# Transformer layer with dilated attention, gated linear recurrence, output projection and norm

A Trainium2 kernel in Tile, and a series of changes to it. Each change is traced through the code, then its result is given.

The first phase forms the attention rows with a seven-product block scheme on fp32 operands split into `F32R` high and low parts, applies rotary factors, and writes queries, keys, values and gates to DRAM scratch. The second phase projects the recurrence heads into `proj` banks, processes them in 128-token blocks in `ps_h` banks, and between blocks lets `take` advance the attention generator, which scores at dilations 16, 4 and 1 into `att` banks. A last phase transposes `y_d`, multiplies by `w_out`, adds the residual and normalizes each 128-row block. Pools hand out slots per tag, dependencies between accesses of a tile by different engines become semaphore waits, and `after` adds edges that keep accumulation groups of one bank in order.

## The kernel

This version passes the check below.

~~~python
from contextlib import ExitStack
import numpy as np
import concourse.bacc as bacc
import concourse.bass as bass
import concourse.tile as tile
from concourse import mybir
from concourse._compat import with_exitstack
from concourse.bass_utils import run_bass_kernel_spmd
F32 = mybir.dt.float32
F32R = mybir.dt.float32r
I32 = mybir.dt.int32
U8 = mybir.dt.uint8
AF = mybir.ActivationFunctionType
ALU = mybir.AluOpType
AX = mybir.AxisListType
PSUM = bass.MemoryType.PSUM
DRAM = bass.MemoryType.DRAM
S = 4096
D = 1024
NB = 32
KT = 8
NH = 8
EPS = 1e-6
NEG = -1e30
TWO_PI = 6.283185307179586
C1 = 6.28125
C2 = float(np.float32(1.9353071795e-03))
C3 = TWO_PI - C1 - C2
MAGIC = 12582912.0
BIG = 1.0e19
ORDER = ["A0", "A1", "A2", "A3", "H0", "H1", "H2", "H3"]
def cols(t, r, d, j, n, p=slice(None)):
    return t[p].rearrange("p (g r u) -> p r g u", r=d, u=8)[:, r, 16 * j : 16 * (j + n)]
@with_exitstack
def layer(ctx: ExitStack, tc: tile.TileContext, x, xT, xP, pos, w_in, w_out, nw, anw, hnw, lbraw, fnw,
          ident_in, mask_in, trih_in, invf_in, out):
    nc = tc.nc
    V, A, G, T = nc.vector, nc.scalar, nc.gpsimd, nc.tensor
    dma = nc.sync.dma_start
    const = ctx.enter_context(tc.tile_pool(name="const", bufs=1))
    dram = ctx.enter_context(tc.tile_pool(name="scratch", bufs=1, space=DRAM))
    qk_d = [dram.tile([128, 4, S], F32, name=f"qk_d{p}") for p in range(4)]
    v_d = [dram.tile([S, 2, 128], F32, name=f"v_d{p}") for p in range(4)]
    xh_d = [dram.tile([4, 128, 1024], F32, name=f"xh_d{t}") for t in range(NB // 2)]
    sg_d = dram.tile([S, 512], F32, name="sg_d")
    y_d = dram.tile([S, D], F32, name="y_d")
    ml_d = dram.tile([NH, 2, 2, S], F32, name="ml_d")
    omlb_d = dram.tile([1, 512], F32, name="omlb_d")
    rstd_d = dram.tile([1, S], F32, name="rstd_d")
    ident = const.tile([128, 128], F32, name="ident")
    mask = const.tile([128, 3, 256], F32, name="mask")
    caus = const.tile([128, 128], U8, name="caus")
    nwt = const.tile([128, KT], F32, name="nwt")
    nnwt = const.tile([128, KT], F32, name="nnwt")
    mid = ExitStack()
    wp = mid.enter_context(tc.tile_pool(name="wp", bufs=8))
    xp = mid.enter_context(tc.tile_pool(name="xp", bufs=2))
    one = ExitStack()
    p1p = one.enter_context(tc.tile_pool(name="p1p", bufs=2))
    ssq = p1p.tile([128, NB], F32, name="ssq", bufs=1)
    rstd = p1p.tile([128, NB], F32, name="rstd", bufs=1)
    rcos = p1p.tile([128, NB, 16], F32, name="rcos", bufs=1)
    rsin = p1p.tile([128, NB, 16], F32, name="rsin", bufs=1)
    rstdn = const.tile([128, NB], F32, name="rstdn")
    dma(nwt, nw)
    V.tensor_scalar(nnwt, nwt, -1.0, None, op0=ALU.mult)
    def rotary_tables():
        su = p1p.tile([128, 2, 512], F32, name="C", bufs=3).rearrange("p g c -> p (g c)")
        ang, kk, wrap = (su[:, 256 * i : 256 * (i + 1)].rearrange("p (b e) -> p b e", e=8) for i in range(3))
        pf, inv, pt = su[:, 768 : 768 + NB], su[:, 800:808], su[:, 832 : 832 + NB].bitcast(I32)
        dma(pt, pos)
        dma(inv, invf_in)
        V.tensor_copy(pf, pt)
        V.tensor_tensor(ang, pf.unsqueeze(2).to_broadcast([128, NB, 8]), inv.unsqueeze(1).to_broadcast([128, NB, 8]),
                        op=ALU.mult)
        V.tensor_scalar(kk, ang, 1.0 / TWO_PI, MAGIC, op0=ALU.mult, op1=ALU.add)
        V.tensor_scalar(kk, kk, MAGIC, None, op0=ALU.subtract)
        for c in (C1, C2, C3):
            V.scalar_tensor_tensor(ang, kk, -c, ang, op0=ALU.mult, op1=ALU.add)
        lim = 3.1415925
        V.tensor_scalar(kk, ang, TWO_PI / 4, None, op0=ALU.add)
        V.tensor_scalar(wrap, kk, TWO_PI / 2, -TWO_PI, op0=ALU.is_gt, op1=ALU.mult)
        V.tensor_tensor(kk, kk, wrap, op=ALU.add)
        for t in (ang, kk):
            V.tensor_scalar(t, t, lim, -lim, op0=ALU.min, op1=ALU.max)
        A.activation(rsin[:, :, 8:16], ang, AF.Sin)
        V.tensor_scalar(rsin[:, :, 0:8], rsin[:, :, 8:16], -1.0, None, op0=ALU.mult)
        for n in range(2):
            A.activation(rcos[:, :, 8 * n : 8 * n + 8], kk, AF.Sin)
    def constants():
        trih = p1p.tile([128, 128], F32, name="trih", tag="gvA", bufs=1)
        for t, src in ((ident, ident_in), (mask, mask_in), (trih, trih_in)):
            dma(t, src)
        V.tensor_scalar(caus, trih, 0.0, None, op0=ALU.is_gt)
    def lower_bounds():
        lb = p1p.tile([4, 2, 128], F32, name="lb", tag="sg")
        mx = p1p.tile([4, 128], F32, name="lbm", bufs=1)
        dma(lb, lbraw.rearrange("t (h e) -> h t e", h=4))
        V.tensor_max(mx, lb[:, 0], lb[:, 1])
        for t in range(2):
            V.tensor_sub(lb[:, t], lb[:, t], mx)
        A.activation(lb, lb, AF.Exp)
        V.tensor_add(mx, lb[:, 0], lb[:, 1])
        V.reciprocal(mx, mx)
        V.tensor_mul(mx, mx, lb[:, 1])
        dma(omlb_d.rearrange("o (h e) -> (o h) e", h=4), mx)
    def rsqrt(pool, u, n, scale, eps, tag):
        m = pool.tile([128, n], F32, name=tag + "m")
        V.tensor_scalar(m, u, scale, eps, op0=ALU.mult, op1=ALU.add)
        r = pool.tile([128, n], F32, name=tag + "r")
        A.activation(r, m, AF.Ln)
        A.activation(r, r, AF.Exp, scale=-0.5)
        q = pool.tile([128, n], F32, name=tag + "q")
        V.tensor_mul(q, r, r)
        V.tensor_mul(q, q, m)
        V.tensor_scalar(q, q, -0.5, 1.5, op0=ALU.mult, op1=ALU.add)
        V.tensor_mul(r, r, q)
        return r
    def after(i, j):
        tc.add_manual_dep(i.ins, j.ins.name, mybir.DependencyInfo(mybir.DependencyClass.NoSync, mybir.DependencyReason.DATA),
                          reason="order of accumulation groups in a bank")
    def fetch_w(g, k, rp, tag, bufs):
        raw = rp.tile([128, 512], F32, name=tag, bufs=bufs)
        dma(raw, w_in[g, k])
        return raw
    def load_w(g, raws=()):
        for k in range(KT):
            raw = raws[k] if k < len(raws) else fetch_w(g, k, xp, "raw", 3)
            hi = wp.tile([128, 512], F32R, name="whi", bufs=8)
            lo = wp.tile([128, 512], F32R, name="wlo", bufs=8)
            for c, s in ((slice(0, 128), nnwt), (slice(128, 512), nwt)):
                A.activation(hi[:, c], raw[:, c], AF.Copy, scale=s[:, k : k + 1])
                V.scalar_tensor_tensor(lo[:, c], raw[:, c], s[:, k : k + 1], hi[:, c].bitcast(F32),
                                       op0=ALU.mult, op1=ALU.subtract)
            yield hi, lo
    def split_tile(src, lo_eng, pool, tag, bufs):
        t = pool.tile([128, 1024], F32R, name=tag, bufs=bufs)
        hi, lo = t[:, 0:512], t[:, 512:1024]
        A.activation(hi, src, AF.Copy)
        lo_eng.tensor_tensor(lo, src, hi.bitcast(F32), op=ALU.subtract)
        return t
    def parts(t):
        return t[:, 0:512], t[:, 512:1024]
    def project(X, W):
        ps = ps_t.tile([128, 512], F32, name="att")
        for k in range(KT):
            hi, lo = X[k // 4]
            c = slice((k % 4) * 128, (k % 4 + 1) * 128)
            whi, wlo = W[k]
            T.matmul(ps, hi[:, c], whi, start=(k == 0), stop=False)
            T.matmul(ps, hi[:, c], wlo, start=False, stop=False)
            T.matmul(ps, lo[:, c], whi, start=False, stop=(k == KT - 1))
        return ps
    def load_pair(t, g):
        res = []
        with tc.high_priority():
            for q in range(4):
                if g == 4:
                    raw = xp.tile([128, 512], F32, name="raw", bufs=3)
                    dma(raw, xP[t, :, q * 512 : (q + 1) * 512])
                    xs = split_tile(raw, G, xp, "xs", 5)
                    dma(xh_d[t][q], xs.bitcast(F32))
                else:
                    xs = xp.tile([128, 1024], F32R, name="xs", bufs=5)
                    dma(xs.bitcast(F32), xh_d[t][q])
                res.append(parts(xs))
        return res
    def accumulate(groups):
        first = None
        for k in range(KT):
            for g, (o, pairs) in enumerate(groups):
                for n, (l, r) in enumerate(pairs(k)):
                    m = T.matmul(o, l, r, start=first is None, stop=(k == KT - 1 and g == len(groups) - 1 and n == 2))
                    if first is None:
                        first = m
                    elif k == 0 and n == 0:
                        after(m, first)
    def project_T(X, W):
        ps = ps_p.tile([128, 512], F32, name="proj")
        def pairs(c):
            def f(k):
                xs = slice(k % 2 * 256, k % 2 * 256 + 256)
                (xh, xl), (wh, wl) = X[k // 2], W[k]
                return (wh[:, c], xh[:, xs]), (wh[:, c], xl[:, xs]), (wl[:, c], xh[:, xs])
            return f
        accumulate([(ps[:, 256 * n : 256 * (n + 1)], pairs(slice(128 * n, 128 * (n + 1)))) for n in range(2)])
        return ps
    def project_N(X, W):
        ps = ps_p.tile([128, 512], F32, name="proj")
        def pairs(n):
            def f(k):
                a = k % 2 * 256 + n * 128
                xs, c = slice(a, a + 128), slice(256, 512)
                (xh, xl), (wh, wl) = X[k // 2], W[k]
                return (xh[:, xs], wh[:, c]), (xh[:, xs], wl[:, c]), (xl[:, xs], wh[:, c])
            return f
        accumulate([(ps[:, 256 * n : 256 * (n + 1)], pairs(n)) for n in range(2)])
        return ps
    def row_stats(t):
        s2 = p1p.tile([128, 2, 2], F32, name="s2")
        for i in range(2):
            for h in range(2):
                xr = xp.tile([128, 512], F32, name="raw", bufs=3)
                dma(xr, x[(2 * t + i) * 128 : (2 * t + i + 1) * 128, h * 512 : (h + 1) * 512])
                A.activation(xr, xr, AF.Square, accum_out=s2[:, i, h : h + 1])
        V.tensor_add(ssq[:, 2 * t : 2 * t + 2], s2[:, :, 0], s2[:, :, 1])
        r = rsqrt(p1p, ssq[:, 2 * t : 2 * t + 2], 2, 1.0 / D, EPS, "rs")
        V.tensor_copy(rstd[:, 2 * t : 2 * t + 2], r)
    def sigm(e):
        V.tensor_scalar(e, e, BIG, 1.0, op0=ALU.min, op1=ALU.add)
        A.activation(e, e, AF.Ln)
        A.activation(e, e, AF.Exp, scale=-1.0)
    def attn_rows(P, b, C, gv):
        bs = slice(b * 128, (b + 1) * 128)
        t2 = p1p.tile([128, 2, 4, 16], F32, name="rot")
        c = C[:, :, 0:256].rearrange("p g (q e) -> p g q e", q=4)
        for n in range(2):
            sn = rsin[:, b : b + 1, 8 * n : 8 * n + 8].unsqueeze(1).to_broadcast([128, 2, 4, 8])
            V.tensor_mul(t2[:, :, :, 8 * n : 8 * n + 8], c[:, :, :, 8 - 8 * n : 16 - 8 * n], sn)
        c16 = c[:, :, :, 0:16]
        V.tensor_mul(c16, c16, rcos[:, b : b + 1, :].unsqueeze(1).to_broadcast([128, 2, 4, 16]))
        V.tensor_add(c16, c16, t2)
        hl = p1p.tile([128, 2, 2, 128], F32R, name="hl")
        rv = C[:, :, 256:384].rearrange("p g (q e) -> p g q e", q=2)
        V.tensor_copy(hl[:, :, :, 0:64], rv)
        G.tensor_tensor(hl[:, :, :, 64:128], rv, hl[:, :, :, 0:64].bitcast(F32), op=ALU.subtract)
        for g in range(2):
            dma(v_d[2 * P + g][bs], hl[:, g].bitcast(F32))
        pt_ = ps_x.tile([128, 512], F32, name="tr")
        for g in range(2):
            for q in range(2):
                T.transpose(pt_[:, g * 256 + q * 128 : g * 256 + (q + 1) * 128], C[:, g, q * 128 : (q + 1) * 128], ident)
        st = p1p.tile([128, 2, 4, 128], F32R, name="stk")
        p4 = pt_.rearrange("p (g n c) -> p g n c", g=2, n=2)
        A.activation(st[:, :, 0:2], p4, AF.Copy)
        V.tensor_sub(st[:, :, 2:4], p4, st[:, :, 0:2].bitcast(F32))
        for g in range(2):
            dma(qk_d[2 * P + g][:, :, bs], st[:, g].bitcast(F32))
        e = p1p.tile([128, 2, 128], F32, name="sg")
        A.activation(e, C[:, :, 384:512], AF.Exp, scale=-1.0)
        sigm(e)
        V.tensor_mul(e, e, C[:, :, 384:512])
        V.tensor_mul(e, e, gv)
        dma(sg_d[bs, P * 256 : (P + 1) * 256], e.rearrange("p g c -> p (g c)"))
    hst = {}
    def load_vec(pool, p):
        c = slice(p * 128, (p + 1) * 128)
        v0 = pool.tile([128, 128], F32, name="gv0H", bufs=1)
        dma(v0, hnw[:, c].partition_broadcast(128))
        v1 = pool.tile([128, 2], F32, name="gv1", bufs=2)
        dma(v1[:, 0:1], omlb_d[:, c].rearrange("o c -> c o"))
        V.tensor_scalar(v1[:, 1:2], v1[:, 0:1], -1.0, None, op0=ALU.mult)
        return v0, v1
    def hgrn_gates(t, ps):
        omlb, nomlb = hvec[1][:, 0:1], hvec[1][:, 1:2]
        rb = hp.tile([128, 256], F32, name="hrb", bufs=1)
        dma(rb, rstd_d[:, t * 256 : (t + 1) * 256].partition_broadcast(128))
        z = hp.tile([128, 2, 256], F32, name="hz", bufs=1)
        e = hp.tile([128, 2, 256], F32, name="he", bufs=1)
        V.tensor_tensor(z, ps.rearrange("p (a c) -> p a c", a=2), rb.unsqueeze(1).to_broadcast([128, 2, 256]), op=ALU.mult)
        A.activation(e, z, AF.Exp, scale=-1.0)
        sigm(e)
        G.tensor_tensor(z[:, 1], z[:, 1], e[:, 1], op=ALU.mult)
        cum = hp.tile([128, 256], F32, name="hcum", bufs=1)
        A.activation(cum, e[:, 0], AF.Ln, scale=nomlb, bias=1.0)
        V.tensor_tensor_scan(cum, keep, cum, 0.0, op0=ALU.mult, op1=ALU.add)
        c2 = cum.rearrange("p (n c) -> p n c", n=2)
        V.scalar_tensor_tensor(c2, c2[:, :, 127:128].to_broadcast([128, 2, 128]), -0.5, c2, op0=ALU.mult, op1=ALU.add)
        ea = hp.tile([128, 256], F32, name="hea", bufs=2)
        A.activation(ea, cum, AF.Exp)
        A.activation(cum, cum, AF.Exp, scale=-1.0)
        qd = hp.tile([128, 256], F32, name="hqd", bufs=2)
        G.tensor_tensor(qd, z[:, 1], ea, op=ALU.mult)
        kd = hp.tile([128, 256], F32, name="hkd", bufs=2)
        V.scalar_tensor_tensor(kd, e[:, 0], omlb, cum, op0=ALU.mult, op1=ALU.mult)
        return qd, kd, ea
    def hgrn_values(t, ps):
        n0 = 2 * t % 4
        if n0 == 0:
            hst["gv"] = hp.tile([128, 4, 256], F32, name="hgv", bufs=2)
            hst["ss"] = hp.tile([128, 4], F32, name="hss", bufs=2)
        gv = hst["gv"][:, n0 : n0 + 2]
        for n in range(2):
            b = 2 * t + n
            A.activation(gv[:, n], ps[:, 256 * n : 256 * (n + 1)], AF.Copy, scale=rstdn[:, b : b + 1])
        e = hp.tile([128, 2, 128], F32, name="heg", bufs=1)
        A.activation(e, gv[:, :, 0:128], AF.Exp, scale=-1.0)
        sigm(e)
        G.tensor_tensor(gv[:, :, 0:128], gv[:, :, 0:128], e, op=ALU.mult)
        G.tensor_tensor(gv[:, :, 0:128], gv[:, :, 0:128], hvec[0].unsqueeze(1).to_broadcast([128, 2, 128]), op=ALU.mult)
    def hgrn_block(hh, b, qd, kd, g):
        st = hst
        vo = st["gv"][:, b % 4, 128:256]
        p = ps_h.tile([128, 512], F32, name=f"hp{b % 2 + 1}")
        T.transpose(p[:, 0:128], kd, ident)
        k = hp.tile([128, 128], F32, name="hk", bufs=2)
        A.activation(k, p[:, 0:128], AF.Copy)
        T.matmul(p[0:64, 0:128], kd[:, 0:64], qd, start=True, stop=True)
        T.matmul(p[64:128, 64:128], kd[:, 64:128], qd[:, 64:128], start=True, stop=True)
        att = atts[b % 2]
        V.copy_predicated(att, caus, p[:, 0:128])
        kv = T.matmul(p[:, 128:256], k, vo, start=True, stop=True)
        po = p[:, 256:384]
        o1 = T.matmul(po, att, vo, start=True, stop=(b == 0))
        after(o1, kv)
        if b > 0:
            sp = hp.tile([128, 128], F32, name="hs", bufs=2)
            V.tensor_scalar(sp, st["R"], st["g"], g, op0=ALU.mult, op1=ALU.mult)
            T.matmul(po, qd, sp, start=False, stop=True)
        R = hp.tile([128, 128], F32, name="hR", bufs=2)
        if b > 0:
            V.tensor_add(R, p[:, 128:256], sp)
        else:
            V.tensor_copy(R, p[:, 128:256])
        st["R"], st["g"] = R, g
        A.activation(vo, po, AF.Copy)
        A.activation(p[:, 384:512], vo, AF.Square, accum_out=st["ss"][:, b % 4 : b % 4 + 1])
        if b % 4 == 3:
            r = rsqrt(hp, st["ss"], 4, 1.0 / 128, EPS, "hr")
            gv = st["gv"]
            for i in range(4):
                V.scalar_tensor_tensor(gv[:, i, 128:256], gv[:, i, 128:256], r[:, i : i + 1], gv[:, i, 0:128],
                                       op0=ALU.mult, op1=ALU.mult)
            b0 = b - 3
            yv = y_d[b0 * 128 : (b0 + 4) * 128, 512 + hh * 128 : 512 + (hh + 1) * 128].rearrange("(i r u) c -> i u r c", r=16, u=8)
            for i in range(4):
                dma(yv[i], gv[:, i, 128:256])
    def load_qk(h, c0, n):
        cs = slice(c0, c0 + n)
        qk = qk_d[h // 2][64 * (h % 2) : 64 * (h % 2) + 64]
        for t, u0, u1 in ((KH, 1, 1), (KL, 3, 3), (QS, 0, 2)):
            dma(t[0:64, cs].bitcast(F32), qk[:, u0, cs])
            dma(t[64:128, cs].bitcast(F32), qk[:, u1, cs])
    def queries(d, r, j0):
        if d == 1:
            return QS[:, 128 * j0 : 128 * (j0 + 4)]
        q = tp.tile([128, 512], F32R, name="qc", bufs=2)
        if d == 16:
            v = QS.rearrange("p (g r u) -> p r g u", r=16, u=8)[:, r : r + 2]
            G.tensor_copy(q.rearrange("p (r g u) -> p r g u", r=2, u=8), v)
        else:
            G.tensor_copy(q.rearrange("p (g u) -> p g u", u=8), cols(QS, r, d, j0, 4))
        return q
    def score(h, d, r, j0, q, ml, loc):
        ps = ps_t.tile([128, 512], F32, name="att")
        pt = tp.tile([128, 512], F32, name="pt", bufs=5)
        off = 0
        parts = []
        for j in (j0, j0 + 1):
            nk = 2 if j else 1
            o = ps[:, off : off + 128 * nk]
            ks = (r, d, j - nk + 1, nk)
            T.matmul(o, q[:, j % 2 * 128 : (j % 2 + 1) * 128], cols(KH, *ks), start=True, stop=False)
            T.matmul(o, q[:, j % 2 * 128 : (j % 2 + 1) * 128], cols(KL, *ks), start=False, stop=True)
            parts.append((j, nk, o, off))
            off += 128 * nk
        for j, nk, o, off in parts:
            if d == 1:
                m, l = ml[:, 0, j, 2:3], ml[:, 1, j, 2:3]
            else:
                c = j * d + r
                m, l = ml[:, 0, c : c + 1], ml[:, 1, c : c + 1]
            p_ = pt[:, off : off + 128 * nk]
            V.tensor_tensor_reduce(out=p_, in0=o, in1=mask[:, (1, 4, 16).index(d), 256 - 128 * nk : 256], scale=-0.125, scalar=3e38,
                                   op0=ALU.add, op1=ALU.min, accum_out=m)
            A.activation(p_, p_, AF.Exp, scale=-1.0, bias=m, accum_out=l)
            for k in range(nk):
                loc[(j - nk + 1 + k, j)] = pt[:, off + 128 * k : off + 128 * (k + 1)]
    def flip(d, j0, nb, loc):
        units = [(k, q) for k in (j0, j0 + 1) for q in (k, k + 1) if q < nb]
        w = 128 * len(units)
        ps = ps_t.tile([128, 512], F32, name="att")
        for n, u in enumerate(units):
            T.transpose(ps[:, n * 128 : (n + 1) * 128], loc[u], ident)
        ph = tp.tile([128, 512], F32R, name="ph", bufs=4)
        pl = tp.tile([128, 512], F32R, name="pl", bufs=4)
        A.activation(ph[:, :w], ps[:, :w], AF.Copy)
        V.tensor_sub(pl[:, :w], ps[:, :w], ph[:, :w].bitcast(F32))
        return {u: (ph, pl, n * 128) for n, u in enumerate(units)}
    def weigh(seq, out):
        po = ps_o.tile([128, 512], F32, name="po")
        steps = [(v, pp[:, o : o + 128 * n], c, n) for (v, (ph, pl, o), c, n) in seq for pp in (ph, pl)]
        for s, (v, rh, c, n) in enumerate(steps):
            T.matmul(po[:, 128 * c : 128 * (c + n)], v, rh, start=(s == 0), stop=(s == len(steps) - 1))
        return po
    def other(po, o, c=slice(0, 512)):
        t = tp.tile([128, 512], F32, name="pot", bufs=2)
        A.activation(t[o : o + 64, c], po[64 - o : 128 - o, c], AF.Copy)
        return t[o : o + 64, c]
    def exchange(h, di, ml, nat):
        d = (16, 4)[di]
        md = ml_d[h, di]
        ps = ps_t.tile([64, 128], F32, name="att")
        T.transpose(ps, ml.rearrange("i q c -> i (q c)"), ident)
        mt = tp.tile([64, 128], F32, name="mt", tag="mr", bufs=1)
        V.tensor_copy(mt, ps)
        for q in range(2):
            if d == 16:
                mv = md[q].rearrange("(j g r u) -> j r g u", g=16, r=d, u=8)
                for j in range(2):
                    dma(mv[j], mt[32 * q + 16 * j : 32 * q + 16 * (j + 1)].rearrange("r (g u) -> r g u", u=8))
            else:
                mv = md[q].rearrange("(j g r u) -> r j g u", g=16, r=d, u=8)
                for r in range(d):
                    dma(mv[r], mt[32 * q + r : 32 * (q + 1) : d].rearrange("j (g u) -> j g u", u=8))
        mr = tp.tile([32, 2, 128], F32, name="mr", tag="mr", bufs=1)
        dma(mr, md.rearrange("q (b i) -> b q i", i=128))
        return mr
    def arrive(di, mr, nat):
        ps = ps_t.tile([128, 2, 32], F32, name="att")
        for q in range(2):
            T.transpose(ps[:, q], mr[:, q], ident[0:32, 0:32])
        V.tensor_copy(nat[:, :, :, di], ps)
    def head(h):
        p, i = h // 2, h % 2
        nat = tp.tile([128, 2, NB, 3], F32, name="nat", bufs=2)
        pend = []
        for di, d in enumerate((16, 4, 1)):
            nb = NB // d
            sv = v_d[p].rearrange("(j g r u) q c -> r j g u q c", g=16, r=d, u=8)
            ml = nat if d == 1 else tp.tile([128, 2, NB], F32, name="ml", bufs=1)
            loc = {}
            ready = []
            for r in range(d):
                loc[r] = {}
                for j in range(0, nb, 2):
                    ready.append(("s", r, j))
            flips = [(r, j, min(j + 2, nb - 2)) for r in range(d) for j in range(0, nb, 2)]
            fl, carry, grp = {}, None, []
            vh = None
            for n in range(len(ready) + 2):
                if n < len(ready):
                    _, r, j = ready[n]
                    if n % 2 == 0:
                        qc = queries(d, r, j)
                    score(h, d, r, j, qc[:, 256 * (n % 2) : 256 * (n % 2 + 1)], ml, loc[r])
                    yield 1.0
                done = n - 2
                while flips and flips[0][0] * (nb // 2) + flips[0][2] // 2 <= done:
                    r, j, _ = flips.pop(0)
                    first = (j % 4 == 0) if d != 16 else (r % 2 == 0)
                    if first:
                        vh = tp.tile([128, 4, 128], F32R, name="vh", bufs=3)
                        if d == 16:
                            for n2 in range(4):
                                dma(vh[:, n2].bitcast(F32), sv[r + n2 // 2, n2 % 2, :, :, i, :])
                        elif d == 4:
                            for n2 in range(4):
                                dma(vh[:, n2].bitcast(F32), sv[r, j + n2, :, :, i, :])
                        else:
                            dma(vh.bitcast(F32), v_d[p][j * 128 : (j + 4) * 128, i, :].rearrange("(j p) c -> p j c", p=128))
                        fl = {}
                    f = flip(d, j, nb, loc[r])
                    fl.update({(r,) + u: x for u, x in f.items()})
                    yield 1.0
                    if first:
                        continue
                    if d == 16:
                        r0 = r - 1
                        seq = [(vh[:, 2 * n2], fl[(r0 + n2, 0, 0)], 2 * n2, 2) for n2 in range(2)]
                        seq += [(vh[:, 2 * n2 + 1], fl[(r0 + n2, 1, 1)], 2 * n2 + 1, 1) for n2 in range(2)]
                        po = weigh(seq, None)
                        pv = po.rearrange("p (r g u) -> p r g u", r=2, u=8)
                        V.tensor_tensor(OA[0:64].rearrange("p (g r u) -> p r g u", r=16, u=8)[:, r0 : r0 + 2],
                                        pv[0:64], other(po, 0).rearrange("p (r g u) -> p r g u", r=2, u=8), op=ALU.add)
                        yield 1.0
                        continue
                    j0 = j - 2
                    if j0 == 0:
                        carry = None
                    seq = [(vh[:, n2], fl[(r, j0 + n2, j0 + n2)], n2, 2) for n2 in (0, 2, 1)]
                    seq.append((vh[:, 3], fl[(r, j0 + 3, j0 + 3)], 3, 1))
                    if carry is not None:
                        seq.append(carry + (0, 1))
                    po = weigh(seq, None)
                    if j0 + 4 < nb:
                        carry = (vh[:, 3], fl[(r, j0 + 3, j0 + 4)])
                    if d == 4:
                        V.tensor_tensor(cols(OA, r, 4, j0, 4, slice(64, 128)), po[64:128].rearrange("p (g u) -> p g u", u=8),
                                        other(po, 64).rearrange("p (g u) -> p g u", u=8), op=ALU.add)
                        yield 1.0
                        continue
                    g = j0 // 4
                    if g % 2 == 0:
                        o1 = tp.tile([128, 512], F32, name="o1", bufs=2)
                    c1 = slice(256 * (g % 2), 256 * (g % 2 + 1))
                    for e, c in ((0, slice(0, 256)), (64, slice(256, 512))):
                        V.tensor_tensor(o1[e : e + 64, c1], po[e : e + 64, c], other(po, e, c), op=ALU.add)
                    if h + 1 < NH and g:
                        load_qk(h + 1, 512 * (g - 1), 512)
                        if g == 7:
                            load_qk(h + 1, 512 * g, 512)
                    yield 1.0
                    if g % 2:
                        yield from finish(h, 4 * (g - 1), o1, nat)
                if di and n == 3:
                    arrive(di - 1, pend.pop(), nat)
            if d != 1:
                pend.append(exchange(h, di, ml, nat))
    def finish(h, b0, o1, nat):
        bs = slice(b0 * 128, (b0 + 8) * 128)
        sg = tp.tile([128, 8, 64], F32, name="sgt", bufs=1)
        dma(sg, sg_d[bs, 64 * h : 64 * h + 64].rearrange("(i p) c -> p i c", p=128))
        nm, ls = nat[:, 0, b0 : b0 + 8], nat[:, 1, b0 : b0 + 8]
        top = tp.tile([128, 8], F32, name="top", bufs=1)
        V.tensor_reduce(top, nm, axis=AX.X, op=ALU.min)
        wt = tp.tile([128, 8, 3], F32, name="wt", bufs=1)
        V.tensor_sub(wt, top.unsqueeze(2).to_broadcast([128, 8, 3]), nm)
        A.activation(wt, wt, AF.Exp)
        dw = tp.tile([128, 8, 3], F32, name="dw", bufs=1)
        V.tensor_mul(dw, wt, ls)
        den = tp.tile([128, 8], F32, name="den", bufs=1)
        V.reduce_sum(den, dw, axis=AX.X)
        V.tensor_mul(den, den, den)
        pr = tp.tile([128, 8, 3, 64], F32, name="pr", bufs=1)
        for u in range(4):
            ps = ps_t.tile([128, 2, 3, 64], F32, name="att")
            b = u // 2 * 4 + u % 2
            for n in range(2):
                c = slice((b0 + b + 2 * n) * 128, (b0 + b + 2 * n + 1) * 128)
                T.transpose(ps[:, n, 0:2].rearrange("p a b -> p (a b)"), OA[:, c], ident)
            T.transpose(ps[:, :, 2], o1[:, u * 128 : (u + 1) * 128], ident)
            bs2 = slice(b, b + 3, 2)
            V.tensor_tensor(pr[:, bs2], ps, wt[:, bs2].unsqueeze(3).to_broadcast([128, 2, 3, 64]), op=ALU.mult)
            yield 1.0
        num = pr[:, :, 1]
        G.tensor_tensor(num, pr[:, :, 0], num, op=ALU.add)
        G.tensor_tensor(num, num, pr[:, :, 2], op=ALU.add)
        sq = pr[:, :, 0]
        A.activation(sq, num, AF.Square)
        ss = tp.tile([128, 8], F32, name="nss", bufs=1)
        V.reduce_sum(ss, sq, axis=AX.X)
        V.scalar_tensor_tensor(ss, den, 64 * EPS, ss, op0=ALU.mult, op1=ALU.add)
        r = rsqrt(tp, ss, 8, 1.0 / 64, 0.0, "nr")
        G.tensor_tensor(num, num, r.unsqueeze(2).to_broadcast([128, 8, 64]), op=ALU.mult)
        G.tensor_tensor(num, num, sg, op=ALU.mult)
        dma(y_d[bs, 64 * h : 64 * h + 64].rearrange("(i p) c -> p i c", p=128), num)
        yield 0.5
    HEAD_COST = 48 * 2 + 24 + 4 * 4.5
    def attention():
        for c0 in range(0, S, 1024):
            load_qk(0, c0, 1024)
            yield 0.0
        for h in range(NH):
            yield from head(h)
    def take(budget):
        while budget > 0 and queue:
            c = next(queue[0], None)
            if c is None:
                queue.pop(0)
            else:
                budget -= c
        return budget
    psq = ExitStack()
    ps_m = psq.enter_context(tc.tile_pool(name="ps_m", bufs=5, space=PSUM))
    ps_x = psq.enter_context(tc.tile_pool(name="ps_x", bufs=3, space=PSUM))
    w1 = one.enter_context(tc.tile_pool(name="w1", bufs=20))
    def plain_w(P, j):
        res = []
        for k in range(4):
            raw = fetch_w(2 * P, 4 * j + k, xp, "raw", 3)
            hi = wp.tile([128, 512], F32R, name="whi", bufs=8)
            lo = wp.tile([128, 512], F32R, name="wlo", bufs=8)
            s = nwt[:, 4 * j + k : 4 * j + k + 1]
            A.activation(hi, raw, AF.Copy, scale=s)
            V.scalar_tensor_tensor(lo, raw, s, hi.bitcast(F32), op0=ALU.mult, op1=ALU.subtract)
            res.append((hi, lo))
        return res
    def summed_w(P, W):
        W.update({n: [None] * 4 for n in ("T1", "T2", "T3", "T4", "B22")})
        for k in range(4):
            B = []
            for j in range(2):
                tag, shape, bufs, dt = ("stk", [128, 2, 4, 128], 2, F32R) if 2 * k + j in (3, 4) else ("C", [128, 2, 512], 3, F32)
                r = p1p.tile(shape, dt, name=tag, bufs=bufs)
                if dt == F32R:
                    r = r.rearrange("p n q c -> p n (q c)").bitcast(F32)
                s = nwt[:, 4 * j + k : 4 * j + k + 1]
                for n in range(2):
                    dma(r[:, n], w_in[2 * P + n, 4 * j + k])
                    A.activation(r[:, n], r[:, n], AF.Copy, scale=s)
                B += [r[:, 0], r[:, 1]]
            b11, b12, b21, b22 = B
            def unit(name, src):
                W[name][k] = parts(split_tile(src, V, w1, "tw", 20))
            unit("B22", b22)
            V.tensor_tensor(b11, b12, b11, op=ALU.subtract)
            t2 = p1p.tile([128, 512], F32, name="tmp", bufs=2)
            V.tensor_tensor(t2, b22, b11, op=ALU.subtract)
            unit("T2", t2)
            unit("T1", b11)
            V.tensor_tensor(b12, b22, b12, op=ALU.subtract)
            unit("T3", b12)
            V.tensor_tensor(b21, b21, t2, op=ALU.subtract)
            unit("T4", b21)
    def load_unit(t, then=None):
        a, X = {}, {}
        for i, j in ((0, 0), (1, 0), (1, 1), (0, 1)):
            a[i, j] = p1p.tile([128, 512], F32, name="xr", bufs=5)
            dma(a[i, j], xT[2 * t + i, :, j * 512 : (j + 1) * 512])
        def split(name, src, eng):
            X[name] = parts(split_tile(src, eng, *((p1p, "ss", 3) if name in ("S2", "S3", "S4") else (xp, "xs", 5))))
        split("A11", a[0, 0], V)
        if then:
            then()
        s1 = p1p.tile([128, 512], F32, name="tmp", bufs=2)
        G.tensor_tensor(s1, a[1, 1], a[1, 0], op=ALU.add)
        s2 = p1p.tile([128, 512], F32, name="tmp", bufs=2)
        G.tensor_tensor(s2, s1, a[0, 0], op=ALU.subtract)
        split("S2", s2, V)
        split("A12", a[0, 1], G)
        split("S1", s1, G)
        V.tensor_tensor(a[1, 0], a[0, 0], a[1, 0], op=ALU.subtract)
        split("S3", a[1, 0], G)
        G.tensor_tensor(s2, a[0, 1], s2, op=ALU.subtract)
        split("S4", s2, G)
        split("A22", a[1, 1], G)
        return X
    def half(ps, X, W, start=True):
        for k in range(4):
            c = slice(k * 128, (k + 1) * 128)
            (hi, lo), (whi, wlo) = X, W[k]
            T.matmul(ps, hi[:, c], whi, start=start and k == 0, stop=False, skip_group_check=not start)
            T.matmul(ps, hi[:, c], wlo, start=False, stop=False, skip_group_check=not start)
            T.matmul(ps, lo[:, c], whi, start=False, stop=(k == 3), skip_group_check=not start)
    def plain_products(t, X, W, C0, third=True):
        pa = ps_m.tile([128, 512], F32, name="m")
        half(pa, X["A11"], W["B11"])
        u2 = p1p.tile([128, 512], F32, name="u2", bufs=2)
        A.activation(u2, pa, AF.Copy)
        pe = None
        if third:
            pe = ps_m.tile([128, 512], F32, name="m")
            half(pe, X["S4"], W["B22"])
        half(pa, X["A12"], W["B21"], start=False)
        A.activation(C0[:, 0], pa, AF.Copy, scale=rstd[:, 2 * t : 2 * t + 1])
        return u2, pe
    def unit_rows(P, t, X, W, gv, C0, begun):
        u2, pe = begun
        b0, b1 = 2 * t, 2 * t + 1
        C1 = p1p.tile([128, 2, 512], F32, name="C", bufs=3)
        if pe is None:
            pe = ps_m.tile([128, 512], F32, name="m")
            half(pe, X["S4"], W["B22"])
        pb = ps_m.tile([128, 512], F32, name="m")
        half(pb, X["S2"], W["T2"])
        V.tensor_tensor(u2, pb, u2, op=ALU.add)
        pc = ps_m.tile([128, 512], F32, name="m")
        half(pc, X["S1"], W["T1"])
        u4 = p1p.tile([128, 512], F32, name="u4", bufs=1)
        V.tensor_tensor(u4, pc, u2, op=ALU.add)
        V.tensor_tensor(C0[:, 1], pe, u4, op=ALU.add)
        A.activation(C0[:, 1], C0[:, 1], AF.Copy, scale=rstd[:, b0 : b0 + 1])
        pd = ps_m.tile([128, 512], F32, name="m")
        half(pd, X["S3"], W["T3"])
        V.tensor_tensor(C1[:, 1], pd, u4, op=ALU.add)
        half(pd, X["A22"], W["T4"], start=False)
        V.tensor_tensor(C1[:, 0], pd, u2, op=ALU.add)
        A.activation(C1, C1, AF.Copy, scale=rstd[:, b1 : b1 + 1])
        attn_rows(P, b0, C0, gv)
        attn_rows(P, b1, C1, gv)
    def row_tile():
        return p1p.tile([128, 2, 512], F32, name="C", bufs=3)
    rotary_tables()
    W = {"B11": plain_w(0, 0)}
    def tables_done():
        tc.strict_bb_all_engine_barrier()
        A.preload_act_table_set("natural_log_exp_and_others")
    X = load_unit(0, tables_done)
    W["B21"] = plain_w(0, 1)
    summed_w(0, W)
    constants()
    for P in range(2):
        if P:
            W = {"B11": plain_w(1, 0), "B21": plain_w(1, 1)}
            summed_w(1, W)
        gv = p1p.tile([128, 2, 128], F32, name="gvA", bufs=1)
        dma(gv, anw[:, P * 256 : (P + 1) * 256].rearrange("o (g c) -> o g c", g=2).partition_broadcast(128))
        early = None
        for t in range(NB // 2):
            if not P and t != 1:
                row_stats(t)
            if early:
                C0, begun = early
                early = None
            else:
                C0 = row_tile()
                begun = plain_products(t, X, W, C0)
            Xn = load_unit((t + 1) % (NB // 2)) if (P, t) != (1, NB // 2 - 1) else None
            if (P, t) == (0, 0):
                row_stats(1)
                C0n = row_tile()
                early = C0n, plain_products(1, Xn, W, C0n, third=False)
            unit_rows(P, t, X, W, gv, C0, begun)
            X = Xn
            if (P, t) == (0, 3):
                lower_bounds()
            if (P, t) == (1, 2):
                pr_ = ps_x.tile([128, 512], F32, name="tr")
                T.transpose(pr_[0:32, 0:128], rstd, ident)
                rr = p1p.tile([32, 128], F32, name="rr", bufs=1)
                V.tensor_copy(rr.rearrange("b (u r) -> b r u", r=16), pr_[0:32, 0:128].rearrange("b (r u) -> b r u", u=8))
                T.transpose(pr_[:, 128:160], rr, ident[0:32, 0:32])
                V.tensor_copy(rstdn, pr_[:, 128:160])
                dma(rstd_d.rearrange("o (b p) -> (o b) p", p=128), rr)
    one.close()
    psq.close()
    ps_p = ctx.enter_context(tc.tile_pool(name="ps_p", bufs=1, space=PSUM))
    ps_t = ctx.enter_context(tc.tile_pool(name="ps_t", bufs=4, space=PSUM))
    ps_o = ctx.enter_context(tc.tile_pool(name="ps_o", bufs=1, space=PSUM))
    ps_h = ctx.enter_context(tc.tile_pool(name="ps_h", bufs=1, space=PSUM))
    two = ExitStack()
    big = two.enter_context(tc.tile_pool(name="big", bufs=1))
    tp = two.enter_context(tc.tile_pool(name="tp", bufs=2))
    QS = big.tile([128, S], F32R, name="QS")
    KH = big.tile([128, S], F32R, name="KH")
    KL = big.tile([128, S], F32R, name="KL")
    OA = big.tile([128, S], F32, name="OA")
    queue = [attention()]
    rate = NH * HEAD_COST / (4 * NB - 20)
    left = 0.0
    three = ExitStack()
    hp = three.enter_context(tc.tile_pool(name="hp", bufs=1))
    atts = []
    for i in range(2):
        t = hp.tile([128, 128], F32, name=f"att{i}", bufs=1)
        V.memset(t, 0.0)
        atts.append(t)
    keep = hp.tile([128, 256], F32, name="keep", bufs=1)
    V.memset(keep, 1.0)
    V.memset(keep[:, 0:256:128], 0.0)
    X = load_pair(0, 4)
    W = list(load_w(4))
    for _ in range(4):
        next(queue[0])
    for g in range(4, 8):
        hvec = load_vec(hp, g - 4)
        for t in range(NB // 2):
            qd, kd, ea = hgrn_gates(t, project_T(X, W))
            hgrn_values(t, project_N(X, W))
            if (g, t) != (7, NB // 2 - 1):
                X = load_pair((t + 1) % (NB // 2), g + (t + 1) // (NB // 2))
            for n in range(2):
                c = slice(128 * n, 128 * (n + 1))
                hgrn_block(g - 4, 2 * t + n, qd[:, c], kd[:, c], ea[:, 128 * n + 127 : 128 * n + 128])
                left = take(left + rate)
        if g < 7:
            W = list(load_w(g + 1))
    def fetch_wo(n, k, rp, tag, bufs):
        raw = rp.tile([128, 512], F32, name=tag, bufs=bufs)
        dma(raw, w_out[k * 128 : (k + 1) * 128, n * 512 : (n + 1) * 512])
        return raw
    def split_wo(raw, hi, lo):
        A.activation(hi, raw, AF.Copy)
        V.tensor_sub(lo, raw, hi.bitcast(F32))
        return hi, lo
    def load_y(b):
        res = []
        for hf in range(2):
            yt = xp.tile([128, 512], F32, name="raw", bufs=3)
            dma(yt, y_d[b * 128 : (b + 1) * 128, hf * 512 : (hf + 1) * 512])
            pt_ = ps_h.tile([128, 512], F32, name=f"hp{hf + 1}")
            for k in range(4):
                c = slice(k * 128, (k + 1) * 128)
                T.transpose(pt_[:, c], yt[:, c], ident)
            res.append(parts(split_tile(pt_, V, xp, "xs", 5)))
        return res
    WO = [[], []]
    for k in range(KT):
        raw = fetch_wo(0, k, xp, "raw", 3)
        WO[0].append(split_wo(raw, wp.tile([128, 512], F32R, name="whi", bufs=8), wp.tile([128, 512], F32R, name="wlo", bufs=8)))
    three.close()
    fp = two.enter_context(tc.tile_pool(name="fp", bufs=2))
    raws = [fetch_wo(1, k, fp, "woraw", 4) for k in range(4)]
    fnwt = fp.tile([128, D], F32, name="fnwt", bufs=1)
    dma(fnwt, fnw.partition_broadcast(128))
    take(10 ** 9)
    Y = [load_y(0), load_y(1)]
    ps0 = [project(Y[0], WO[0]), project(Y[1], WO[0])]
    w1hi = big.tile([128, S], F32R, name="w1hi", tag="QS")
    w1lo = big.tile([128, S], F32R, name="w1lo", tag="KH")
    xr4 = big.tile([128, S], F32, name="xr4", tag="KL")
    for k in range(KT):
        raw = raws[k] if k < 4 else fetch_wo(1, k, fp, "woraw", 4)
        c = slice(k * 512, (k + 1) * 512)
        WO[1].append(split_wo(raw, w1hi[:, c], w1lo[:, c]))
    xrs = {}
    def residual(b, n, ps):
        if b not in xrs:
            xrs[b] = xr4[:, b % 4 * D : (b % 4 + 1) * D]
            dma(xrs[b], x[b * 128 : (b + 1) * 128, :])
        cn = slice(n * 512, (n + 1) * 512)
        V.tensor_add(xrs[b][:, cn], ps, xrs[b][:, cn])
    def final_norm(b):
        xr = xrs.pop(b)
        ss = fp.tile([128, 2], F32, name="fss")
        for n in range(2):
            sq = fp.tile([128, 512], F32, name="fsq")
            A.activation(sq, xr[:, n * 512 : (n + 1) * 512], AF.Square, accum_out=ss[:, n : n + 1])
        V.tensor_add(ss[:, 0:1], ss[:, 0:1], ss[:, 1:2])
        r = rsqrt(fp, ss[:, 0:1], 1, 1.0 / D, EPS, "fr")
        V.scalar_tensor_tensor(xr, xr, r, fnwt, op0=ALU.mult, op1=ALU.mult)
        dma(out[b * 128 : (b + 1) * 128, :].rearrange("(u r) c -> r u c", r=16), xr)
    for b in range(2):
        residual(b, 0, ps0[b])
    for b in range(2):
        residual(b, 1, project(Y[b], WO[1]))
        final_norm(b)
    Yn = load_y(2)
    for b in range(2, NB):
        Yb, Yn = Yn, load_y(b + 1) if b + 1 < NB else None
        for n in range(2):
            residual(b, n, project(Yb, WO[n]))
        final_norm(b)
    two.close()
    mid.close()
def kernel(x, positions, w_in, w_out, mix_norm_w, attn_out_norm_w, hgrn_out_norm_w, hgrn_lb_raw, final_norm_w):
    f = np.float32
    xs = np.ascontiguousarray(x[0])
    xc = np.ascontiguousarray(xs.reshape(NB, 8, 16, D).transpose(0, 2, 1, 3)).reshape(S, D)
    xT = np.ascontiguousarray(xc.reshape(NB, 128, KT, 128).transpose(0, 3, 2, 1)).reshape(NB, 128, D)
    idx = []
    for name in ORDER:
        p = int(name[1])
        if name[0] == "A":
            for t in range(4):
                idx.append(np.arange(128) + 512 * t + 128 * p)
        else:
            for t in (1, 0, 3, 2):
                idx.append(np.arange(128) + 2048 + 512 * t + 128 * p)
    idx = np.concatenate(idx)
    w = np.ascontiguousarray(w_in[0][:, idx].reshape(KT, 128, 8, 512).transpose(2, 0, 1, 3))
    i = np.arange(128)
    ms = []
    for m in (16, 4, 1):
        n = m * (i // (8 * m) * 8 + i % 8) + i // 8 % m
        for lower in (False, True):
            ms.append(np.where((n[:, None] >= n[None, :]) if lower else (n[:, None] <= n[None, :]), 0.0, NEG).astype(f))
    arrays = {
        "x": xc,
        "xT": xT,
        "xP": np.ascontiguousarray(xs.reshape(NB // 2, 256, KT, 128).transpose(0, 3, 2, 1)).reshape(NB // 2, 128, 2 * D),
        "pos": np.ascontiguousarray(positions[0].reshape(NB, 8, 16).transpose(2, 1, 0).reshape(128, NB)),
        "w_in": w,
        "w_out": np.ascontiguousarray(w_out[0]),
        "nw": np.ascontiguousarray(mix_norm_w[0].reshape(KT, 128).T),
        "anw": np.ascontiguousarray(attn_out_norm_w[0].reshape(1, 512)),
        "hnw": np.ascontiguousarray(hgrn_out_norm_w[0].reshape(1, 512)),
        "lbraw": np.ascontiguousarray(hgrn_lb_raw),
        "fnw": np.ascontiguousarray(final_norm_w.reshape(1, D)),
        "ident_in": np.eye(128, dtype=f),
        "mask_in": np.concatenate(ms, axis=1).reshape(128, 3, 256),
        "trih_in": ((i[:, None] <= i[None, :]) - 0.5).astype(f),
        "invf_in": np.tile((f(500000.0) ** (-np.arange(8, dtype=f) * f(0.125))).astype(f), (128, 1)),
    }
    nc = bacc.Bacc("TRN2", target_bir_lowering=False, num_devices=1)
    args = [nc.dram_tensor(n, a.shape, mybir.dt.from_np(a.dtype), kind="ExternalInput").ap() for n, a in arrays.items()]
    o = nc.dram_tensor("out", (S, D), F32, kind="ExternalOutput").ap()
    with tile.TileContext(nc, schedule_with_timeline_sim=True) as tc:
        layer(tc, *args, o)
    r = run_bass_kernel_spmd(nc, [arrays], core_ids=[0])
    return r.results[0]["out"].reshape(1, S, D)
~~~

## The check

Each version is built for the chip and then run in the instruction-level simulator with its race detector on. The run must end, and the outputs must be finite and agree with the reference within bounds. A version can fail by a data race (a PSUM bank conflict among them), a semaphore race, a deadlock, NaN or inf, wrong values, a read of memory that it has not written, or a refusal by the build. The simulator fills memory that was never written with NaN and refuses most reads of bytes that still belong to an earlier tile. Tile gives a tile its slot at its first write; tiles of one tag take their slots in the order in which the code first writes them, while other ready work may be reordered; a deadlock over slots is found when the kernel is built.

## Change 1, to the kernel above

~~~diff
--- before.py
+++ after.py
@@ -705,7 +705,7 @@
                 dma(rstd_d.rearrange("o (b p) -> (o b) p", p=128), rr)
     one.close()
     psq.close()
-    ps_p = ctx.enter_context(tc.tile_pool(name="ps_p", bufs=1, space=PSUM))
+    ps_p = ctx.enter_context(tc.tile_pool(name="ps_p", bufs=2, space=PSUM))
     ps_t = ctx.enter_context(tc.tile_pool(name="ps_t", bufs=4, space=PSUM))
     ps_o = ctx.enter_context(tc.tile_pool(name="ps_o", bufs=1, space=PSUM))
     ps_h = ctx.enter_context(tc.tile_pool(name="ps_h", bufs=1, space=PSUM))
~~~

The change raises `bufs` of the PSUM pool `ps_p` from 1 to 2, so the tag `proj` gets a second slot. Two things are to be checked: whether the slots of `ps_p`, `ps_t`, `ps_o` and `ps_h` together fit the eight PSUM banks, and whether each `proj` tile is fully read by `hgrn_gates` or `hgrn_values` before its slot is written again.

The Trainium skill's page "PSUM — Partial Sum Buffer" gives eight banks of 2 KiB per partition, and a `[128, 512]` F32 tile fills one. `psq.close()` has returned the banks of `ps_m` and `ps_x`, so four pools divide all eight. `ps_p` holds one tag, `proj`, now with two slots. `ps_t` holds `att` with `bufs=4`, and `ps_o` holds `po` with one slot. `ps_h` holds two tags, because `name=f"hp{b % 2 + 1}"` yields `hp1` and `hp2`, one slot each. The sum is 2 + 4 + 1 + 2 = 9. The pools open in that order: the first three take seven banks, one remains, and `ps_h` needs two.

A `proj` tile of `project_T` is read by the `V.tensor_tensor(z, ...)` of `hgrn_gates`. One of `project_N` is read by the two `AF.Copy` activations of `hgrn_values`. A slot is handed on after those reads, so a second slot only loosens the order and this place holds. The ninth bank does not exist, so `ps_h` cannot be placed when the kernel is built.

Verdict: the build refuses it.

Result: the version was refused by the build.

~~~text
ValueError: Not enough space for pool "ps_h" with 4 kb per partition, max_allocated=0 in MemoryType.PSUM. There was 1 banks left
  Pool allocated at kernel.py:711
  line 860, in kernel: layer(tc, *args, o)
~~~

## Change 2, to the kernel above

~~~diff
--- before.py
+++ after.py
@@ -288,40 +288,54 @@
         sigm(e)
         G.tensor_tensor(gv[:, :, 0:128], gv[:, :, 0:128], e, op=ALU.mult)
         G.tensor_tensor(gv[:, :, 0:128], gv[:, :, 0:128], hvec[0].unsqueeze(1).to_broadcast([128, 2, 128]), op=ALU.mult)
-    def hgrn_block(hh, b, qd, kd, g):
-        st = hst
-        vo = st["gv"][:, b % 4, 128:256]
-        p = ps_h.tile([128, 512], F32, name=f"hp{b % 2 + 1}")
-        T.transpose(p[:, 0:128], kd, ident)
-        k = hp.tile([128, 128], F32, name="hk", bufs=2)
-        A.activation(k, p[:, 0:128], AF.Copy)
-        T.matmul(p[0:64, 0:128], kd[:, 0:64], qd, start=True, stop=True)
-        T.matmul(p[64:128, 64:128], kd[:, 64:128], qd[:, 64:128], start=True, stop=True)
-        att = atts[b % 2]
-        V.copy_predicated(att, caus, p[:, 0:128])
-        kv = T.matmul(p[:, 128:256], k, vo, start=True, stop=True)
-        po = p[:, 256:384]
-        o1 = T.matmul(po, att, vo, start=True, stop=(b == 0))
-        after(o1, kv)
-        if b > 0:
-            sp = hp.tile([128, 128], F32, name="hs", bufs=2)
-            V.tensor_scalar(sp, st["R"], st["g"], g, op0=ALU.mult, op1=ALU.mult)
-            T.matmul(po, qd, sp, start=False, stop=True)
-        R = hp.tile([128, 128], F32, name="hR", bufs=2)
-        if b > 0:
-            V.tensor_add(R, p[:, 128:256], sp)
-        else:
-            V.tensor_copy(R, p[:, 128:256])
-        st["R"], st["g"] = R, g
-        A.activation(vo, po, AF.Copy)
-        A.activation(p[:, 384:512], vo, AF.Square, accum_out=st["ss"][:, b % 4 : b % 4 + 1])
-        if b % 4 == 3:
+    def hgrn_pair(hh, t, qd, kd, ea):
+        st, n0 = hst, 2 * t % 4
+        p = ps_h.tile([128, 512], F32, name="hp1")
+        both = [slice(128 * n, 128 * (n + 1)) for n in range(2)]
+        vo = [st["gv"][:, n0 + n, 128:256] for n in range(2)]
+        for c in both:
+            T.transpose(p[:, c], kd[:, c], ident)
+        k = hp.tile([128, 256], F32, name="hk", bufs=1)
+        A.activation(k, p[:, 0:256], AF.Copy)
+        for c in both:
+            T.matmul(p[0:64, c], kd[:, c.start : c.start + 64], qd[:, c], start=True, stop=True)
+        for c in both:
+            T.matmul(p[64:128, c.start + 64 : c.stop], kd[:, c.start + 64 : c.stop], qd[:, c.start + 64 : c.stop],
+                     start=True, stop=True)
+        V.copy_predicated(att.rearrange("p (n c) -> p n c", n=2), caus.unsqueeze(1).to_broadcast([128, 2, 128]),
+                          p[:, 0:256].rearrange("p (n c) -> p n c", n=2))
+        last = None
+        for n, c in enumerate(both):
+            last = T.matmul(p[:, 256 + 128 * n : 384 + 128 * n], k[:, c], vo[n], start=True, stop=True)
+        for n, c in enumerate(both):
+            b = 2 * t + n
+            if b:
+                sp = hp.tile([128, 128], F32, name="hs", bufs=2)
+                V.tensor_scalar(sp, st["R"], st["g"], ea[:, c.stop - 1 : c.stop], op0=ALU.mult, op1=ALU.mult)
+            m = T.matmul(p[:, c], att[:, c], vo[n], start=True, stop=(b == 0))
+            after(m, last)
+            last = m
+            if b:
+                last = T.matmul(p[:, c], qd[:, c], sp, start=False, stop=True)
+                after(last, m)
+            R = hp.tile([128, 128], F32, name="hR", bufs=2)
+            kv = p[:, 256 + 128 * n : 384 + 128 * n]
+            if b:
+                V.tensor_add(R, kv, sp)
+            else:
+                V.tensor_copy(R, kv)
+            st["R"], st["g"] = R, ea[:, c.stop - 1 : c.stop]
+        vo2 = st["gv"][:, n0 : n0 + 2, 128:256]
+        A.activation(vo2, p[:, 0:256].rearrange("p (n c) -> p n c", n=2), AF.Copy)
+        for n in range(2):
+            A.activation(k[:, 0:128], vo[n], AF.Square, accum_out=st["ss"][:, n0 + n : n0 + n + 1])
+        if n0 == 2:
             r = rsqrt(hp, st["ss"], 4, 1.0 / 128, EPS, "hr")
             gv = st["gv"]
             for i in range(4):
                 V.scalar_tensor_tensor(gv[:, i, 128:256], gv[:, i, 128:256], r[:, i : i + 1], gv[:, i, 0:128],
                                        op0=ALU.mult, op1=ALU.mult)
-            b0 = b - 3
+            b0 = 2 * t - 2
             yv = y_d[b0 * 128 : (b0 + 4) * 128, 512 + hh * 128 : 512 + (hh + 1) * 128].rearrange("(i r u) c -> i u r c", r=16, u=8)
             for i in range(4):
                 dma(yv[i], gv[:, i, 128:256])
@@ -705,7 +719,7 @@
                 dma(rstd_d.rearrange("o (b p) -> (o b) p", p=128), rr)
     one.close()
     psq.close()
-    ps_p = ctx.enter_context(tc.tile_pool(name="ps_p", bufs=1, space=PSUM))
+    ps_p = ctx.enter_context(tc.tile_pool(name="ps_p", bufs=2, space=PSUM))
     ps_t = ctx.enter_context(tc.tile_pool(name="ps_t", bufs=4, space=PSUM))
     ps_o = ctx.enter_context(tc.tile_pool(name="ps_o", bufs=1, space=PSUM))
     ps_h = ctx.enter_context(tc.tile_pool(name="ps_h", bufs=1, space=PSUM))
@@ -721,11 +735,8 @@
     left = 0.0
     three = ExitStack()
     hp = three.enter_context(tc.tile_pool(name="hp", bufs=1))
-    atts = []
-    for i in range(2):
-        t = hp.tile([128, 128], F32, name=f"att{i}", bufs=1)
-        V.memset(t, 0.0)
-        atts.append(t)
+    att = hp.tile([128, 256], F32, name="att", bufs=1)
+    V.memset(att, 0.0)
     keep = hp.tile([128, 256], F32, name="keep", bufs=1)
     V.memset(keep, 1.0)
     V.memset(keep[:, 0:256:128], 0.0)
@@ -740,10 +751,9 @@
             hgrn_values(t, project_N(X, W))
             if (g, t) != (7, NB // 2 - 1):
                 X = load_pair((t + 1) % (NB // 2), g + (t + 1) // (NB // 2))
-            for n in range(2):
-                c = slice(128 * n, 128 * (n + 1))
-                hgrn_block(g - 4, 2 * t + n, qd[:, c], kd[:, c], ea[:, 128 * n + 127 : 128 * n + 128])
-                left = take(left + rate)
+            left = take(left + rate)
+            hgrn_pair(g - 4, t, qd, kd, ea)
+            left = take(left + rate)
         if g < 7:
             W = list(load_w(g + 1))
     def fetch_wo(n, k, rp, tag, bufs):
@@ -759,7 +769,7 @@
         for hf in range(2):
             yt = xp.tile([128, 512], F32, name="raw", bufs=3)
             dma(yt, y_d[b * 128 : (b + 1) * 128, hf * 512 : (hf + 1) * 512])
-            pt_ = ps_h.tile([128, 512], F32, name=f"hp{hf + 1}")
+            pt_ = ps_p.tile([128, 512], F32, name="proj")
             for k in range(4):
                 c = slice(k * 128, (k + 1) * 128)
                 T.transpose(pt_[:, c], yt[:, c], ident)
~~~

The change replaces `hgrn_block` with `hgrn_pair`, which handles two blocks in one `hp1` bank, gives `ps_p` two slots and moves `load_y` to `proj`. Two things are to be checked: whether no `start=True` matmul in `p` falls between the two matmuls of an output accumulation, and whether `copy_predicated` has read the scores in `p[:, 0:256]` before output matmuls overwrite those columns.

Only the output has a sum of two matmuls in `p`: `m` with `start=True`, and for `b > 0` the product of `qd` and `sp` with `start=False`. `last` enters the loop as the second value matmul. `after(m, last)` puts the first `m` behind it, `after(last, m)` puts the second addend behind `m`, and the next turn's `after(m, last)` puts block two behind the finished sum. Accesses to one bank of one tile also keep code order, which places the first value matmul ahead. The Trainium skill's page "PSUM — Partial Sum Buffer" says such a start clears bits, not data, so columns 256 to 511 stay readable for `R`. No start falls inside a sum.

`copy_predicated` reads `p[:, 0:256]` and writes `att`. Each `m` reads `att[:, c]` and overwrites `p[:, c]`, so it waits on that instruction twice over. Partitions 64 to 127 of each block's first 64 columns still hold transposed keys, but `caus` is false there and `att` keeps its zero. The banks are 2 + 4 + 1 + 1 = 8.

Verdict: it passes the check.

Result: the version passed the check.

## Change 3, on top of change 2

~~~diff
--- before.py
+++ after.py
@@ -302,8 +302,8 @@
         for c in both:
             T.matmul(p[64:128, c.start + 64 : c.stop], kd[:, c.start + 64 : c.stop], qd[:, c.start + 64 : c.stop],
                      start=True, stop=True)
-        V.copy_predicated(att.rearrange("p (n c) -> p n c", n=2), caus.unsqueeze(1).to_broadcast([128, 2, 128]),
-                          p[:, 0:256].rearrange("p (n c) -> p n c", n=2))
+        for c in both:
+            V.copy_predicated(att[:, c], caus, p[:, c])
         last = None
         for n, c in enumerate(both):
             last = T.matmul(p[:, 256 + 128 * n : 384 + 128 * n], k[:, c], vo[n], start=True, stop=True)
~~~

The change splits the single broadcast `copy_predicated` over both blocks into one call per 128-column half, each with the plain `caus` mask. Two things are to be checked: whether the two calls together write the same elements of `att` from the same scores in `p`, and whether each half of `p` is read before the output matmul that reuses its columns.

`both` holds the slices 0:128 and 128:256, and `att` is one `[128, 256]` tile. The single instruction walked `att` as two runs of 128, with `caus` repeated for each run. Element (s, 128n + j) took the score of `p` at the same position where `caus[s, j]` is true. The call for `n` now covers the 128 columns of run `n` with the same mask and the same scores. The two calls share no element and together cover all 256 columns. Where `caus` is false neither writes, so the zero from `V.memset(att, 0.0)` stays. The contents of `att` are the same.

Block `n`'s output matmul reads `att[:, c]`, which call `n` writes, and overwrites `p[:, c]`, which call `n` reads, so it stands behind that call. Block 0's matmul shares a bank with call 1's source. Both value matmuls follow both calls in the code, accesses to one bank of a tile are serialized, and `after(m, last)` puts the first `m` behind the second value matmul. Each half is read before it is reused.

Verdict: it passes the check.

Result: the version passed the check.

## Change 4, on top of change 2

~~~diff
--- before.py
+++ after.py
@@ -719,7 +719,7 @@
                 dma(rstd_d.rearrange("o (b p) -> (o b) p", p=128), rr)
     one.close()
     psq.close()
-    ps_p = ctx.enter_context(tc.tile_pool(name="ps_p", bufs=2, space=PSUM))
+    ps_p = ctx.enter_context(tc.tile_pool(name="ps_p", bufs=1, space=PSUM))
     ps_t = ctx.enter_context(tc.tile_pool(name="ps_t", bufs=4, space=PSUM))
     ps_o = ctx.enter_context(tc.tile_pool(name="ps_o", bufs=1, space=PSUM))
     ps_h = ctx.enter_context(tc.tile_pool(name="ps_h", bufs=1, space=PSUM))
~~~

The change sets `bufs` of `ps_p` back from 2 to 1, leaving one slot for `proj` in `project_T`, `project_N` and `load_y`. Two things are to be checked: whether every `proj` tile has its last reader ahead of the next tile's first write without a circular wait, and whether the two `load_y` halves can take turns in that slot with their transposes intact.

Each pair writes two `proj` tiles. The first is read by the `V.tensor_tensor(z, ...)` of `hgrn_gates`, the second by the two `AF.Copy` activations of `hgrn_values`. Those readers wait for `rb`, for the one `hz` slot, freed by reads in the previous `hgrn_gates`, and for an `hgv` slot, freed by stores of an earlier group. None of these waits for a later `proj` tile. The code asks for each tile after the previous one's readers, so the slot passes on in order and no circle closes. The banks are 1 + 4 + 1 + 1 = 7 of 8.

In `load_y` each half writes four transposes into four separate 128-column slices of `pt_`. `split_tile` then reads all 512 columns twice, in `A.activation(hi, src, AF.Copy)` and in the subtraction that forms `lo`. The second half's first transpose waits for both reads. `split_tile` needs one of five `xs` slots. Those are freed by matmuls that stand earlier in the code: at first those of the last `project_T` and `project_N`, then those of `project`, which write `att` slots of `ps_t`. Each half is therefore saved whole before the slot is rewritten.

Verdict: it passes the check.

Result: the version passed the check.

## Change 5, on top of change 2

~~~diff
--- before.py
+++ after.py
@@ -769,7 +769,7 @@
         for hf in range(2):
             yt = xp.tile([128, 512], F32, name="raw", bufs=3)
             dma(yt, y_d[b * 128 : (b + 1) * 128, hf * 512 : (hf + 1) * 512])
-            pt_ = ps_p.tile([128, 512], F32, name="proj")
+            pt_ = ps_h.tile([128, 512], F32, name=f"hp{hf + 1}")
             for k in range(4):
                 c = slice(k * 128, (k + 1) * 128)
                 T.transpose(pt_[:, c], yt[:, c], ident)
~~~

The change makes `load_y` take its transpose tile from `ps_h` under the tags `hp1` and `hp2` in place of `proj` in `ps_p`. Two things are to be checked: whether the last `hgrn_pair` has released `hp1` before `load_y` first writes it, and whether all tags of `ps_p`, `ps_t`, `ps_o` and `ps_h` fit in the eight PSUM banks.

The last `hgrn_pair`, at `g` = 7 and `t` = 15, leaves four kinds of readers of its `hp1` tile: the `A.activation` that fills `k`, `V.copy_predicated`, the `V.tensor_add(R, kv, sp)` of each block, and the `A.activation` that fills `vo2`. All stand before `load_y` in the code, and none needs anything that `load_y` makes. The slot goes to `load_y` at its first transpose, after those reads. That place holds.

`hf` takes 0 and 1, so `name=f"hp{hf + 1}"` names two tags, `hp1` and `hp2`. `hgrn_pair` names only `hp1`; `hp2` is new to the pool. Each `[128, 512]` F32 tile is 2 KiB, one whole bank, so `ps_h` needs two banks. `ps_p` keeps `bufs=2`, and `project_T` and `project_N` still use `proj`. The count is `ps_p` 2, `ps_t` 4, `ps_o` 1 and `ps_h` 2, which is 9 against 8 banks. All four pools are opened on `ctx`, and `three.close()` returns only the SBUF of `hp`. The first three pools take seven banks, one remains, and `ps_h` cannot be placed.

Verdict: the build refuses it.

Result: the version was refused by the build.

~~~text
ValueError: Not enough space for pool "ps_h" with 4 kb per partition, max_allocated=0 in MemoryType.PSUM. There was 1 banks left
  Pool allocated at kernel.py:725
  line 870, in kernel: layer(tc, *args, o)
~~~

## Change 6, on top of change 2

~~~diff
--- before.py
+++ after.py
@@ -327,8 +327,9 @@
             st["R"], st["g"] = R, ea[:, c.stop - 1 : c.stop]
         vo2 = st["gv"][:, n0 : n0 + 2, 128:256]
         A.activation(vo2, p[:, 0:256].rearrange("p (n c) -> p n c", n=2), AF.Copy)
+        sq = hp.tile([128, 128], F32, name="hsq", bufs=1)
         for n in range(2):
-            A.activation(k[:, 0:128], vo[n], AF.Square, accum_out=st["ss"][:, n0 + n : n0 + n + 1])
+            A.activation(sq, vo[n], AF.Square, accum_out=st["ss"][:, n0 + n : n0 + n + 1])
         if n0 == 2:
             r = rsqrt(hp, st["ss"], 4, 1.0 / 128, EPS, "hr")
             gv = st["gv"]
~~~

The change sends the elementwise output of the two `AF.Square` activations to a new one-slot tile `hsq` in place of `k[:, 0:128]`. Two things are to be checked: whether SBUF has room for `hsq` beside the other pools open at that point, and whether the sums in `st["ss"]` depend only on `vo[n]`, with no later reader of the squares in `k` or `hsq`.

The Trainium skill's page "SBUF — State Buffer" leaves about 208 KiB usable per partition, 212,992 bytes. With tiles padded to 32 bytes, the pools open when `hp` is placed hold: `const` 3,904, `wp` 16 × 2,048 = 32,768, `xp` 3 × 2,048 + 5 × 4,096 = 26,624, `big` 4 × 16,384 = 65,536, and `tp` 56,544. Together that is 185,376, so no more than 27,616 bytes remain.

In the version it starts from, the tags of `hp` sum to 27,360 bytes: `hgv` 8,192; `hz`, `he`, `hea`, `hqd` and `hkd` 2,048 each; `att`, `keep`, `hrb`, `hcum`, `heg`, `hk`, `hs` and `hR` 1,024 each; `gv0H` 512; and 224 for the small ones. `hsq` is a new tag of 128 × 4 = 512 bytes with its own slot. The pool grows to 27,872, at least 256 bytes too many.

`accum_out` takes its sum from the squares of `vo[n]`, and no line reads the elementwise output, so the sums in `st["ss"]` would be unchanged. The build cannot place `hp`.

Verdict: the build refuses it.

Result: the version was refused by the build.

~~~text
ValueError: Not enough space for pool "hp" with 27.21875 kb per partition, max_allocated=0 in MemoryType.SB. There was 26.8125 kb per partition left
  Pool allocated at kernel.py:738
  line 871, in kernel: layer(tc, *args, o)
~~~

## Change 7, on top of change 2

~~~diff
--- before.py
+++ after.py
@@ -49,7 +49,7 @@
     rstd_d = dram.tile([1, S], F32, name="rstd_d")
     ident = const.tile([128, 128], F32, name="ident")
     mask = const.tile([128, 3, 256], F32, name="mask")
-    caus = const.tile([128, 128], U8, name="caus")
+    caus = const.tile([128, 256], U8, name="caus")
     nwt = const.tile([128, KT], F32, name="nwt")
     nnwt = const.tile([128, KT], F32, name="nnwt")
     mid = ExitStack()
@@ -91,7 +91,8 @@
         trih = p1p.tile([128, 128], F32, name="trih", tag="gvA", bufs=1)
         for t, src in ((ident, ident_in), (mask, mask_in), (trih, trih_in)):
             dma(t, src)
-        V.tensor_scalar(caus, trih, 0.0, None, op0=ALU.is_gt)
+        for n in range(2):
+            V.tensor_scalar(caus[:, 128 * n : 128 * (n + 1)], trih, 0.0, None, op0=ALU.is_gt)
     def lower_bounds():
         lb = p1p.tile([4, 2, 128], F32, name="lb", tag="sg")
         mx = p1p.tile([4, 128], F32, name="lbm", bufs=1)
@@ -302,8 +303,8 @@
         for c in both:
             T.matmul(p[64:128, c.start + 64 : c.stop], kd[:, c.start + 64 : c.stop], qd[:, c.start + 64 : c.stop],
                      start=True, stop=True)
-        V.copy_predicated(att.rearrange("p (n c) -> p n c", n=2), caus.unsqueeze(1).to_broadcast([128, 2, 128]),
-                          p[:, 0:256].rearrange("p (n c) -> p n c", n=2))
+        att = atts[t % 2]
+        V.copy_predicated(att, caus, p[:, 0:256])
         last = None
         for n, c in enumerate(both):
             last = T.matmul(p[:, 256 + 128 * n : 384 + 128 * n], k[:, c], vo[n], start=True, stop=True)
@@ -311,7 +312,7 @@
             b = 2 * t + n
             if b:
                 sp = hp.tile([128, 128], F32, name="hs", bufs=2)
-                V.tensor_scalar(sp, st["R"], st["g"], ea[:, c.stop - 1 : c.stop], op0=ALU.mult, op1=ALU.mult)
+                V.tensor_scalar(sp, st["R"], st["g"], None, op0=ALU.mult)
             m = T.matmul(p[:, c], att[:, c], vo[n], start=True, stop=(b == 0))
             after(m, last)
             last = m
@@ -327,8 +328,9 @@
             st["R"], st["g"] = R, ea[:, c.stop - 1 : c.stop]
         vo2 = st["gv"][:, n0 : n0 + 2, 128:256]
         A.activation(vo2, p[:, 0:256].rearrange("p (n c) -> p n c", n=2), AF.Copy)
+        sq = hp.tile([128, 128], F32, name="hsq", bufs=1)
         for n in range(2):
-            A.activation(k[:, 0:128], vo[n], AF.Square, accum_out=st["ss"][:, n0 + n : n0 + n + 1])
+            A.activation(sq, vo[n], AF.Square, accum_out=st["ss"][:, n0 + n : n0 + n + 1])
         if n0 == 2:
             r = rsqrt(hp, st["ss"], 4, 1.0 / 128, EPS, "hr")
             gv = st["gv"]
@@ -735,8 +737,11 @@
     left = 0.0
     three = ExitStack()
     hp = three.enter_context(tc.tile_pool(name="hp", bufs=1))
-    att = hp.tile([128, 256], F32, name="att", bufs=1)
-    V.memset(att, 0.0)
+    atts = []
+    for i in range(2):
+        t = hp.tile([128, 256], F32, name=f"att{i}", bufs=1)
+        V.memset(t, 0.0)
+        atts.append(t)
     keep = hp.tile([128, 256], F32, name="keep", bufs=1)
     V.memset(keep, 1.0)
     V.memset(keep[:, 0:256:128], 0.0)
~~~

The change widens `caus` to 256 columns, alternates two `att` buffers, gives the squares their own `hsq` tile and computes `sp` without the current `ea` factor. Two things are to be checked: whether both `atts` buffers hold zero wherever `caus` is false and the masked scores elsewhere, and whether `sp` carries every decay factor that `qd` and `R` require.

Both `atts` buffers are cleared by `V.memset(t, 0.0)`, and `atts[t % 2]` alternates them. Each 128-column half of `caus` is `trih` compared with zero. A false element is never written and stays zero, while a true one takes its score. This place holds.

`qd` carries exp(cum − L/2) for a block with log decay L, so `sp` must supply the current block's exp(L/2). `None` drops it, and the carried term, which also enters `R`, comes out exp(−L/2) too large. That is a fault, but it acts only when instructions execute.

SBUF is divided earlier, at the build. Usable space is about 208 KiB, at most 212,992 bytes per partition. `const` grows by 128 to 4,032; `wp` holds 32,768, `xp` 26,624, `big` 65,536 and `tp` 56,544. Together they take 185,504 and leave no more than 27,488. The tags of `hp` came to 27,360 in the version it starts from. A second buffer of 256 × 4 = 1,024 bytes and `hsq` at 512 make 28,896. `hp` does not fit, so nothing reaches execution.

Verdict: the build refuses it.

Result: the version was refused by the build.

~~~text
ValueError: Not enough space for pool "hp" with 28.21875 kb per partition, max_allocated=0 in MemoryType.SB. There was 26.6875 kb per partition left
  Pool allocated at kernel.py:739
  line 875, in kernel: layer(tc, *args, o)
~~~
